# A change to a kernel

A Trainium2 kernel in Tile. Each change is traced through the code before it is run; then its result is given, and at the end why.

## The inputs

From the reference program:

~~~python
D_MODEL = 1024
BATCH = 1
SEQ = 256
DEPTH = 2
N_MIXERS = 2
HEAD_DIM = 64
N_HEADS = D_MODEL // HEAD_DIM
MIX_WIDTH = N_HEADS * HEAD_DIM
N_KV_A = max(1, N_HEADS // 8)
N_KV_B = max(1, N_HEADS // 4)
WINDOW = 128
MOBA_BLOCK = 256
MOBA_TOPK = 3
MOBA_Q_CHUNK = 16
ROPE_THETA = 10000.0
NORM_EPS = 1e-5
NEG = -1e30
N_LAYERS_A = (DEPTH + 1) // 2
N_LAYERS_B = DEPTH // 2
IN_A = 2 * MIX_WIDTH + 2 * N_KV_A * HEAD_DIM
IN_B = 2 * MIX_WIDTH + 2 * N_KV_B * HEAD_DIM
N_ATTN_HEADS = 8
N_KV_HEADS = 2
GQA_GROUP = N_ATTN_HEADS // N_KV_HEADS
ATTN_WIDTH = N_ATTN_HEADS * HEAD_DIM
KV_WIDTH = N_KV_HEADS * HEAD_DIM
ROPE_DIM = HEAD_DIM // 4
ROPE_THETA_2 = 500000.0
DILATED_PATTERNS = ((128, 1), (512, 4), (2048, 16))
ATTN_BLOCK = 128
SSM_HEAD_DIM = 64
SSM_HEADS = 16
SSM_INNER = SSM_HEADS * SSM_HEAD_DIM
SSM_GROUPS = 2
D_STATE = 128
CONV_WIDTH = 4
CHUNK = 128
CONV_CH = SSM_INNER + 2 * SSM_GROUPS * D_STATE
MIX_WIDTH_2 = ATTN_WIDTH + SSM_INNER
Q_END = ATTN_WIDTH
def setup_inputs(seed=0):
    out = dict(first_inputs(seed))
    for name, value in second_inputs(seed + 1).items():
        if name != "x":
            out[name + "_2"] = value
    return out
def setup_inputs(seed=0):
    import zlib
    import numpy as np
    out = dict(_drawn_inputs(seed))
    spreads = {}
    factors = {'norm_g': 4.859,
     'conv_b_2': 4.152,
     'ssm_norm_2': 2.849,
     'norm_ffn_2': 3.151,
     'final_norm_2': 2.86}
    for name, (base, spread) in spreads.items():
        noise = np.random.default_rng([zlib.crc32(name.encode()), seed]).standard_normal(out[name].shape)
        drawn = base * np.exp(spread * noise) if base else spread * noise
        out[name] = __import__('jax').numpy.asarray(drawn.astype(out[name].dtype))
    for name, factor in factors.items():
        out[name] = (out[name] * factor).astype(out[name].dtype)
    return out
~~~

## The kernel

This version passes the check below. Parts that the changes do not touch are left out, as marked.

~~~python
import math
from contextlib import ExitStack
import numpy as np
import concourse.bacc as bacc
import concourse.bass as bass
import concourse.tile as tile
from concourse import mybir
from concourse.bass_utils import run_bass_kernel_spmd
F32 = mybir.dt.float32
F32R = mybir.dt.float32r
BF16 = mybir.dt.bfloat16
I32 = mybir.dt.int32
AF = mybir.ActivationFunctionType
OP = mybir.AluOpType
P = 128
S = 256
D = 1024
KT = 8
EPS = 1e-5
BIG = 1e30
FFN = 2816
KF = FFN // P
HALF = float(np.float32(0.5))
V_NG = 0
V_FG = V_NG + 16
V_NM = V_FG + 8
V_NF = V_NM + 16
V_SN = V_NF + 16
V_DS = V_SN + 16
V_CB = V_DS + 16
V_CW = V_CB + 24
V_SK = V_CW + 96
V_DB = V_SK + 16
V_AL = V_DB + 32
NV = V_AL + 32
C_ID = 0
C_L = C_ID + P
C_U = C_L + P
C_MA = C_U + P
C_MB = C_MA + 384
C_MD = C_MB + 384
C_T1 = C_MD + 384
C_IV = C_T1 + 4 * S
C_SG = C_IV + 1
C_S3 = C_SG + 1
C_S4 = C_S3 + 16
NCST = C_S4 + 16
TWO_PI = 2.0 * math.pi
MAGIC = 12582912.0
PHASES = ["a", "b", "m0", "f0", "m1", "f1", "end"]
class Engine:
    def __init__(self, build, name, real):
        self.build, self.ename, self.real = build, name, real
    def __getattr__(self, op):
        fn = getattr(self.real, op)
        if op == "dma_start":
            return fn
        def call(*args, **kw):
            self.build.account(self.ename, op, args, kw)
            return fn(*args, **kw)
        return call
class Engines:
    def __init__(self, build, nc):
        self.sync = nc.sync
        self.tensor = Engine(build, "PE", nc.tensor)
        self.vector = Engine(build, "DVE", nc.vector)
        self.scalar = Engine(build, "ACT", nc.scalar)
        self.gpsimd = Engine(build, "POOL", nc.gpsimd)
class Chain:
    def __init__(self, gen, ready):
        self.gen = gen
        self.ready = ready
        self.last = {}
class Timed(dict):
    def __init__(self, build):
        super().__init__()
        self.build = build
        self.at = {}
    def __setitem__(self, key, value):
        super().__setitem__(key, value)
        self.at[key] = self.build.cur.ready
class Build:
    LAG = 1
    PAIR = 500.0
    LEAD = 60
    WMIN = 12
    SPARE = 10
    RAW = 6
    CHUNK = 4
    PAGES = 64
    URGENT = 5
    HOP = dict(PE=210.0, DVE=140.0, ACT=150.0, POOL=200.0)
    AHEAD = 500.0
    HEAD_A = 1500.0
    HEAD_B = 1500.0
    HEAD_0 = 1500.0
    HEAD_1 = 700.0
    CALM_H = 2500.0
    CALM_D = 3200.0
    CALM_R = 1500.0
    ORDER_A = "q0 q3 kv q1 q2 z3 z0 z1 z2"
    ORDER_B = "q3 v q0 k q1 z0 q2 z1 z2 z3"
# ... lines 103 to 106 left out
    CUT_A = ((0, 4), (4, 8))
    CUT_B = ((0, 4), (4, 8))
    WIDE = 4
    TAP = 0.0
    XG = 800.0
    RES = 1
    CUT_IN = 4
    SWAP = 100.0
    WARM = 13
    CAPS_AB = 6
    HOLD = "ao", "bo", "fo0", "mo0", "mo1"
    AMPLE = 16
    SLACK = 2000.0
    HOLD_K = 3
    WHOLE = dict()
    TURN = 95.0
    JOINT = dict(a=3, b=3, m0=0, m1=1)
    CUT_T = 10
    CAPS = {'mm': 5, 'sc': 3, 'tr': 2, 'pv': 2}
    def __init__(self, ctx, tc, io):
# ... lines 127 to 135 left out
        def pool(name, bufs, **kw):
            return ctx.enter_context(tc.tile_pool(name=name, bufs=bufs, **kw))
# ... lines 138 to 146 left out
        self.banks = [0.0] * 8
        self.used = dict(mm=0, sc=0, tr=0, pv=0)
        self.sides = []
        self.ups = self.raws = 0
# ... lines 151 to 155 left out
        self.res = Timed(self)
# ... lines 157 to 166 left out
    def name(self, s):
        self.n += 1
        return f"{self.phase}__{s}{self.n}"
    def f(self, shape=(P, 2, S), n="f"):
        self.live += 1
        self.most = max(self.most, self.live)
        return self.fp.tile(list(shape), F32, tag="f", name=self.name(n))
    def drop(self, n=1):
        self.live -= n
    def r(self, shape=(P, 2, S)):
        self.live += 1
        self.most = max(self.most, self.live)
        return self.fp.tile(list(shape), F32R, tag="f", name=self.name("r"))
    def xr(self):
        return self.xp.tile([P, 2, 2, S], F32R, tag="x", name=self.name("x"))
    def small(self, n=2):
        return self.sp.tile([P, n], F32, tag=f"s{n}", name=self.name("s"), bufs=24)
    def bank(self, kind, shape):
        return self.pp.tile(list(shape), F32, tag="b", name=self.name("p"))
# ... lines 186 to 234 left out
    def go(self, gen):
        self.sides.append(Chain(gen, self.cur.ready))
    def until(self, cond):
        while not cond():
            yield "poll"
    def calm(self, ns):
        while max(self.clk["DVE"], self.clk["ACT"]) > self.clk["PE"] + ns:
            yield "poll"
    def bank_at(self, kind, n=1):
        if n > 1:
            if self.used[kind] + n > self.CAPS_AB or len(self.banks) < n:
                return None
            return sorted(self.banks)[n - 1]
        if self.used[kind] >= self.CAPS[kind] or not self.banks:
            return None
        if kind == "mm" and self.used["mm"] >= 3 and len(self.banks) < 4:
            return None
        return min(self.banks)
    def grab(self, kind):
        self.banks.remove(min(self.banks))
        self.used[kind] += 1
    def take(self, kind):
        while self.bank_at(kind) is None or self.bank_at(kind) > self.clk["PE"]:
            yield "poll"
        self.grab(kind)
    def give(self, kind):
        self.banks.append(self.cur.ready)
        self.used[kind] -= 1
    def get(self, *keys):
        while not all(k in self.res for k in keys):
            yield "poll"
        self.cur.ready = max([self.cur.ready] + [self.res.at[k] for k in keys])
        if self.cur.ready > self.clk["PE"]:
            yield "wait"
    def step_sides(self):
        more = True
        nxt = []
        while more:
            more = False
            nxt = []
            for c in list(self.sides):
                if c.ready > self.clk["PE"]:
                    nxt.append(c.ready)
                    continue
                before = self.cur
                self.cur = c
                c.start = c.ready
                c.last = {}
                issued, many = self.count, len(self.sides)
                try:
                    r = next(c.gen)
                except StopIteration:
                    self.sides.remove(c)
                    r = "end"
                if r != "poll" or self.count != issued or len(self.sides) > many:
                    more = True
                self.cur = before
        return min(nxt) if nxt else None
    def seg(self, key, w, unit, k0, k1, kt, xkey, done, mode="T", page=False):
        for a in range(k0, k1, self.CHUNK):
            b = min(a + self.CHUNK, k1)
            n = self.planned.get(key, 0)
            self.planned[key] = n + b - a
            self.plan.append(dict(key=key, w=w, unit=unit, k0=a, k1=b, xkey=xkey, done=done,
                                  mode=mode, phase=self.phase, page=page, first=n == 0, last=n + b - a == kt))
    def plan_tokens(self, key, w, kt, cut):
        late = {}
        for half in range(2):
            for a in range(0, kt, 2):
                for a, b in ((a, a + 2),):
                    stay = half and a >= cut
                    self.plan.append(dict(key=(key, half), w=w, unit=half, k0=a, k1=b, xkey=key, mode="tok2", page=False,
                                          phase=self.phase, first=a == 0, last=b == kt, blocks=(0,) if stay else (0, 1),
                                          keep=stay, parts=late if stay else {}))
        self.plan.append(dict(key=(key, 1), k0=cut, k1=kt, xkey=key, mode="tok2", phase=self.phase, first=False,
                              last=True, blocks=(1,), keep=False, parts=late, again=True, unit=1))
    def feed_dma(self):
        s = self.plan[self.dma_i]
        before = self.cur
# ... lines 314 to 317 left out
        else:
            s["raw"] = self.wraw.tile([P, n, 2 * S if s["mode"] == "tok2" else S], F32, tag="raw", name=self.name("raw"))
# ... lines 320 to 330 left out
    def feed(self):
# ... lines 332 to 337 left out
        while self.cast_i < self.dma_i and self.cast_slot < self.slot + self.LEAD:
# ... lines 339 to 365 left out
            hi = self.fp.tile(shape, F32R, tag="f", name=self.name("hi"))
# ... lines 367 to 369 left out
            else:
                lo = self.fp.tile(shape, F32R, tag="f", name=self.name("lo"))
# ... lines 372 to 391 left out
    def slot_ready(self):
        s = self.plan[self.seg_i]
        k = s["k0"] + self.seg_k
        if (s["xkey"], k) not in self.x or k not in s.get("parts", ()):
            return None
        t = max(self.x.at[s["xkey"], k], s["parts"][k][2])
        if s["first"] and self.seg_k == 0:
            b = self.bank_at("mm", 2 if s["mode"] in ("AB", "tok2") else 1)
            if b is None:
                return None
            t = max(t, b)
        return t
    def emit_tokens(self, s, k, hi, lo, xh, xl):
        nc = self.nc
        if s["first"] and self.seg_k == 0:
            for b in range(2):
                self.grab("mm")
                ps = self.bank("mm", (P, 512))
                self.units[s["key"] + (b,)] = ps
                for i in range(4):
# ... lines 412 to 432 left out
    def emit_slot(self):
# ... lines 434 to 436 left out
        k = s["k0"] + self.seg_k
        first = s["first"] and self.seg_k == 0
        last = s["last"] and k + 1 == s["k1"]
        hi, lo, at = s["parts"][k]
# ... lines 441 to 443 left out
        if s["mode"] == "tok2":
            self.emit_tokens(s, k, hi, lo, xh, xl)
            return
        if first:
            self.grab("mm")
            if s["mode"] == "AB":
                self.grab("mm")
                ps = [self.bank("mm", (P, 2, S)) for i in range(2)]
            elif s["mode"] == "dt":
                ps = self.bank("mm", (32, S))
            else:
                ps = self.bank("mm", (P, 2, S))
            self.units[s["key"]] = ps
        ps = self.units[s["key"]]
        if s["unit"] == 3 and s["xkey"] in self.HOLD and s["last"] and k + self.HOLD_K >= s["k1"]:
            self.hold = True
        if s["mode"] == "dt":
            for i, x in enumerate((xh, xl)):
                nc.tensor.matmul(ps, hi, x, start=first and i == 0, stop=last and i == 1,
                                 skip_group_check=True)
        for m in range(0 if s["mode"] == "dt" else 2):
            c = slice(m * P, (m + 1) * P)
            if s["mode"] == "whole":
                nc.tensor.matmul(ps[:, m, :], hi[:, c], xx, start=first and m == 0, stop=last, skip_group_check=True)
                continue
            if s["mode"] == "AB":
                nc.tensor.matmul(ps[m], hi[:, c], xx, start=first, stop=False, skip_group_check=True)
                nc.tensor.matmul(ps[m][:, 1, :], lo[:, c], xh, start=False, stop=last, skip_group_check=True)
                continue
# ... lines 473 to 477 left out
            for i, (a, b) in enumerate(trio):
                nc.tensor.matmul(out, a, b, start=first and m == 0 and i == 0,
                                 stop=last and i == 2, skip_group_check=True)
        self.seg_k += 1
# ... lines 482 to 513 left out
    def setup(self):
        nc, io = self.nc, self.io
        self.cst = self.cp.tile([P, NCST], F32, name="cst")
        self.vec = self.cp.tile([P, NV], F32, name="vec")
        self.ident = self.cst[:, C_ID:C_ID + P]
        self.t1 = self.cst[:, C_T1:C_T1 + 4 * S].rearrange("p (t s) -> p t s", s=S)
        self.ones = self.cp.tile([P, 2], F32, name="ones")
        nc.gpsimd.memset(self.ones, 1.0)
        self.mhalf = self.cp.tile([P, 2], F32, name="mhalf")
        nc.gpsimd.memset(self.mhalf, -0.5)
        self.cold = self.cp.tile([P, 2], F32, name="cold")
        self.warm = self.cp.tile([P, S], BF16, name="warm")
        self.tc.nc.vector.memset(self.warm, 0.0)
        ps = self.bank("mm", (P, S))
        for i in range(self.WARM):
            self.tc.nc.tensor.matmul(ps, self.warm[:, 0:P], self.warm, start=True, stop=True)
    def setup_late(self):
        nc = self.nc
        self.nsk = self.cp.tile([P, 16], F32, name="nsk")
        nc.vector.tensor_scalar(self.nsk, self.vec[:, V_SK:V_SK + 16], -1.0, None, op0=OP.mult)
        self.vec2 = self.cp.tile([P, 120], F32, name="vec2")
        nc.vector.tensor_scalar(self.vec2, self.vec[:, V_CB:V_CB + 120], HALF, None, op0=OP.mult)
        self.gfm = self.cp.tile([P, KT], F32, name="gfm")
        nc.vector.tensor_mul(self.gfm, self.vec[:, V_FG:V_FG + KT], self.vec[:, V_NM:V_NM + KT])
        self.ea = self.cp.tile([P, 32], F32, name="ea")
        nc.scalar.activation(self.ea, self.vec[:, V_AL:V_AL + 32], AF.Exp)
        self.t2 = self.cp.tile([P, 4, S], F32, name="t2")
        self.identr = self.cp.tile([P, P], F32R, name="identr")
        nc.scalar.activation(self.identr, self.ident, AF.Copy)
        self.negr = self.cp.tile([P, P], F32R, name="negr")
        nc.scalar.activation(self.negr, self.cst[:, C_L:C_L + P], AF.Copy, scale=-BIG)
        self.sel = self.cp.tile([P, 16], BF16, name="sel")
        nc.scalar.activation(self.sel, self.cst[:, C_S3:C_S3 + 16], AF.Copy)
        yield 1
    def v(self, off, i):
        return self.vec[:, off + i:off + i + 1]
    def rotary_tables(self):
        nc = self.nc
        yield from self.get(("k", "b"))
        posi = self.fp.tile([P, S], I32, tag="f", name="posi")
        self.load(posi, self.io["pos"], 1024)
        yield "wait"
        ang = self.f((P, S), n="ang")
        nc.vector.tensor_copy(ang, posi)
        nc.vector.tensor_scalar(ang, ang, self.cst[:, C_IV:C_IV + 1], None, op0=OP.mult)
        yield 1
        c1 = 6.28125
        c2 = float(np.float32(1.93500518798828125e-3))
        c3 = float(np.float32(TWO_PI - c1 - c2))
        lim = float(np.nextafter(np.float32(math.pi), np.float32(0)))
        rs = []
        for quarter, shift in ((0.25, math.pi / 2), (0.0, 0.0)):
            kk = self.f((P, S), n="kk")
            nc.vector.tensor_scalar(kk, ang, float(np.float32(1.0 / TWO_PI)), quarter, op0=OP.mult, op1=OP.add)
            nc.vector.tensor_scalar(kk, kk, MAGIC, None, op0=OP.add)
            nc.vector.tensor_scalar(kk, kk, MAGIC, None, op0=OP.subtract)
            yield 1
            rr = self.f((P, S), n="rr")
            nc.vector.scalar_tensor_tensor(rr, kk, -c1, ang, op0=OP.mult, op1=OP.add)
            nc.vector.scalar_tensor_tensor(rr, kk, -c2, rr, op0=OP.mult, op1=OP.add)
            yield 1
            nc.vector.scalar_tensor_tensor(rr, kk, -c3, rr, op0=OP.mult, op1=OP.add)
            if shift:
                nc.vector.tensor_scalar(rr, rr, float(np.float32(shift)), None, op0=OP.add)
            nc.vector.tensor_scalar(rr, rr, lim, -lim, op0=OP.min, op1=OP.max)
            rs.append(rr)
# ... lines 580 to 600 left out
    def columns(self, accs, ns):
# ... lines 602 to 611 left out
        ps = self.bank("tr", (P, 4))
# ... lines 613 to 620 left out
        if len(accs) == 2:
            t2 = self.small()
            nc.vector.tensor_scalar(t2, ps[:, 2:4], 1.0 / ns, None, op0=OP.mult)
        t = self.small()
        nc.vector.tensor_scalar(t, ps[:, 0:2], 1.0 / ns, EPS, op0=OP.mult, op1=OP.add)
        self.give("tr")
        rc = self.small()
        nc.gpsimd.tensor_tensor(rc, t, self.mhalf, op=OP.pow)
        cols.append(rc)
        if t2 is not None:
            yield 2
            nc.vector.tensor_mul(t2, t2, rc)
            nc.vector.tensor_mul(t2, t2, rc)
            nc.vector.tensor_scalar(t2, t2, EPS, None, op0=OP.add)
            r2 = self.small()
            nc.gpsimd.tensor_tensor(r2, t2, self.mhalf, op=OP.pow)
            yield 2
            rr = self.small()
            nc.vector.tensor_mul(rr, r2, rc)
            cols.append(rr)
        return cols
    def rows(self, rc, key, half=True):
        nc = self.nc
        yield from self.take("tr")
        pr = self.bank("tr", (P, S))
        for b in range(2):
            nc.tensor.transpose(pr[:, b * P:(b + 1) * P], rc[:, b:b + 1].to_broadcast([P, P]), self.ident)
        yield 1
        row = self.f((P, S), n="row")
        nc.vector.tensor_copy(row, pr)
        if half:
            rh = self.f((P, S), n="rowh")
            nc.vector.tensor_scalar(rh, pr, HALF, None, op0=OP.mult)
            self.res["rowh", key] = rh
        self.give("tr")
        if key in PHASES:
            i = PHASES.index(key)
            if i:
                self.drop(self.kept.pop(PHASES[i - 1], 0))
        self.keep(key, 2 if half else 1)
        self.res["row", key] = row
        self.res["rc", key] = rc
    def keep(self, key, n=1):
        self.kept[key] = self.kept.get(key, 0) + n
    def norm(self, accs, key, n=D, half=True):
        cols = yield from self.columns(accs, n)
        yield 2
        if len(cols) == 2:
            yield from self.rows(cols[1], key)
            yield from self.rows(cols[0], (key, "first"), half=False)
            self.keep(key, 1)
        else:
            yield from self.rows(cols[0], key, half)
    def spare(self, ns):
        now = self.cur.ready
        return max(self.clk["ACT"], now) + ns < max(self.clk["DVE"], now)
    def scaled(self, out, src, scale):
        act = self.cost("ACT", "activation", (out, src), dict(scale=scale))
        dve = self.cost("DVE", "tensor_scalar", (out, src), dict(scale=scale))
        if max(self.clk["ACT"], self.cur.ready) + act <= max(self.clk["DVE"], self.cur.ready) + dve:
            self.nc.scalar.activation(out, src, AF.Copy, scale=scale)
        else:
            self.nc.vector.tensor_scalar(out, src, scale, None, op0=OP.mult)
    def both(self, row):
        return row[:, None, :].to_broadcast([P, 2, S])
    def tables(self, base, row, key):
        nc = self.nc
        for i, n in ((1, "tk"), (0, "tq")):
            t = self.f(n=n)
            nc.vector.tensor_mul(t, base[:, 2 * i:2 * i + 2, :], self.both(row))
            self.res[n, key] = t
            self.keep(key)
            yield 1
    def rope(self, ps, nt, tab, mask, key, give=True):
        nc = self.nc
        rot, a = self.f((P, nt, S), n="rot"), self.f((P, nt, S), n="rope")
# ... lines 697 to 700 left out
        nc.vector.tensor_mul(a, ps, c)
        if give:
            self.give("mm")
        yield 1
        nc.vector.tensor_mul(rot, rot, s)
# ... lines 706 to 710 left out
        self.res[key] = a
    def v_tokens(self, ps, row, key):
# ... lines 713 to 724 left out
        nc.scalar.activation(vk, tr, AF.Copy)
        self.give("tr")
        self.res[key] = vk
    def kv_unit(self, key, base, mask):
        def done(ps):
            yield 1
            yield from self.get(("tk", key))
            row = self.res["row", key]
            yield from self.rope(ps[:, 0:1, :], 1, self.res["tk", key], mask, ("k", key), give=False)
            yield from self.v_tokens(ps[:, 1, :], row, ("v", key))
            self.give("mm")
        return done
    def q_unit(self, key, u, mask):
        def done(ps):
            yield 1
            yield from self.get(("tq", key))
            yield from self.rope(ps, 2, self.res["tq", key], mask, ("q", key, u))
        return done
    def gate_unit(self, key, u):
        def done(ps):
# ... lines 745 to 755 left out
            if not two:
                self.give("mm")
            yield self.LAG
            nc.scalar.activation(t, zh, AF.Tanh)
            yield self.LAG
            nc.vector.scalar_tensor_tensor(t, t, 1.0, zh, op0=OP.add, op1=OP.mult)
            self.drop()
            self.res["z", key, u] = t
        return done
    def scores(self, q, k, mask, sinks, key, last):
# ... lines 766 to 776 left out
        for hf, sc in enumerate(scs):
            self.go(self.head(sc, mask, sinks[hf], key + (hf,)))
            self.cur.ready = max(self.cur.ready, self.clk["PE"]) + self.PAIR
            yield "wait"
    def head(self, sc, mask, sink, key):
        nc = self.nc
        sm, pe = self.f((P, 384), n="sm"), self.f((P, 384), n="pe")
        mn, sums = self.small(), self.small()
        parts = ((0, slice(0, 128)), (1, slice(128, 384)))
        for i, c in parts:
            nc.vector.tensor_tensor_reduce(
                out=sm[:, c], in0=sc[:, c], in1=self.cst[:, mask + c.start:mask + c.stop], scale=1.0,
                scalar=(BIG if sink is None else self.nsk[:, sink:sink + 1]),
                op0=OP.add, op1=OP.min, accum_out=mn[:, i:i + 1])
        self.give("sc")
        yield self.LAG
        for i, c in parts:
            nc.scalar.activation(pe[:, c], sm[:, c], AF.Exp, bias=mn[:, i:i + 1], scale=-1.0,
                                 accum_out=sums[:, i:i + 1])
        if sink is not None:
            es = self.small()
            nc.scalar.activation(es, mn, AF.Exp, bias=self.vec[:, V_SK + sink:V_SK + sink + 1], scale=1.0)
        self.drop()
        yield self.LAG
        if sink is not None:
            nc.vector.tensor_add(sums, sums, es)
        inv = self.small()
        nc.vector.reciprocal(inv, sums)
        for i, c in parts:
# ... lines 806 to 815 left out
        self.scaled(pt, tr, 1.0)
        self.give("tr")
        self.res["pt", key] = pt
    def attention(self, key, units, kname, vcols, mask, sinks, finish):
        nc = self.nc
        for u in range(units):
            yield from self.get(("q", key, u), ("k", key), ("v", key))
            q = self.res["q", key, u]
            for j in range(2):
                self.go(self.scores(q[:, j, :], kname(u), mask,
                                    [None if sinks is None else sinks(u, j, hf) for hf in range(2)], (key, u, j), j == 1))
                self.cur.ready = max(self.cur.ready, self.clk["PE"]) + 2 * dict(a=self.HEAD_A, b=self.HEAD_B, m0=self.HEAD_0, m1=self.HEAD_1)[key]
                yield "wait"
                yield from self.calm(self.CALM_H)
                if u >= self.JOINT[key]:
# ... lines 831 to 867 left out
    def split_tiles(self, o, key, u):
        nc = self.nc
        xs = [self.r() for i in range(2)]
        for i, x in enumerate(xs):
            nc.scalar.activation(x[:, 0, :], o[:, i, :], AF.Copy)
        yield self.LAG
        for i, x in enumerate(xs):
            nc.vector.tensor_sub(x[:, 1, :], o[:, i, :], x[:, 0, :].bitcast(F32))
            self.x[key, 2 * u + i] = (x[:, 0, :], x[:, 1, :], x)
        self.drop()
    def joined(self, ps):
        nc = self.nc
        s = self.f(n="sum")
        for m in range(2):
            nc.scalar.activation(s[:, m, :], ps[m][:, 1, :], AF.Copy)
        yield 1
        for m in range(2):
            nc.vector.tensor_add(s[:, m, :], ps[m][:, 0, :], s[:, m, :])
            self.give("mm")
        return s
    def gated_finish(self, key, okey):
        def finish(u, po):
            yield from self.get(("z", key, u))
            o = self.f(n="o")
            self.nc.vector.tensor_mul(o, po, self.res["z", key, u])
            self.drop()
            self.give("pv")
            yield self.LAG
            yield from self.split(o, okey, u)
        return finish
    def out_unit(self, key, u, hkey, hnext, scale):
        def done(ps):
# ... lines 900 to 902 left out
            hn = self.hp.tile([P, 2, S], F32, tag="h", name=self.name("h"))
            if isinstance(ps, list):
                for m in range(2):
                    nc.vector.tensor_add(hn[:, m, :], ps[m][:, 1, :], self.res["h", hkey, u][:, m, :])
                for m in range(2):
                    nc.vector.tensor_add(hn[:, m, :], ps[m][:, 0, :], hn[:, m, :])
                    self.give("mm")
            else:
                nc.vector.tensor_add(hn, ps, self.res["h", hkey, u])
                self.give("mm")
            self.res["h", hnext, u] = hn
            yield 1
# ... lines 915 to 939 left out
    def plan_out(self, key, w, kt, cuts, hkey, hnext, scale):
        n = self.WIDE
        for a, b in cuts:
            whole = b <= self.WHOLE.get(key, 0)
            for u in range(n):
                self.seg((key, u), w, u, a, b, kt, key, self.out_unit(key, u, hkey, hnext, scale),
                         "whole" if whole else "T", page=whole)
        for u in range(n, 4):
            self.seg((key, u), w, u, 0, kt, kt, key, self.out_unit(key, u, hkey, hnext, scale))
# ... lines 949 to 965 left out
        def unit(i, done, mode="T"):
            lst.append((("a", i), w, i, "a", done, mode))
# ... lines 968 to 977 left out
        def side():
            yield from self.get(("row", "a"), "t1")
            yield from self.tables(self.t1, self.res["row", "a"], "a")
            yield from self.get(("v", "a"), ("k", "a"))
            k, v = self.res["k", "a"], self.res["v", "a"]
            yield from self.attention("a", 4, lambda u: k[:, 0, :], lambda u, b, hf: v[:, b, 64 * hf:64 * hf + 64],
                                      C_MA, lambda u, j, hf: 2 * u + j + 8 * hf, self.gated_finish("a", "ao"))
        self.go(side())
    def v_unit_tok(self, key):
        def done(ps):
            yield 1
            yield from self.get(("rc", key))
            rc = self.res["rc", key]
            vt = self.f(n="vt")
            for b in range(2):
                self.nc.scalar.activation(vt[:, b, :], ps[:, b, :], AF.Copy, scale=rc[:, b:b + 1])
            self.give("mm")
            self.keep(key)
            self.res["v", key] = vt
        return done
    def k_unit(self, key, mask):
        def done(ps):
            yield 1
            yield from self.get(("tk", key))
            yield from self.rope(ps, 2, self.res["tk", key], mask, ("k", key))
        return done
# ... lines 1004 to 1007 left out
        def unit(i, done, mode="T"):
            lst.append((("b", i), w, i, "b", done, mode))
# ... lines 1010 to 1014 left out
        def side():
            yield from self.get(("row", "b"))
            yield from self.tables(self.t1, self.res["row", "b"], "b")
            yield from self.get(("v", "b"), ("k", "b"))
            k, v = self.res["k", "b"], self.res["v", "b"]
            def vcols(u, b, hf):
                g = 2 * (u // 2) + hf
                return v[:, b, 64 * g:64 * g + 64]
            yield from self.attention("b", 4, lambda u: k[:, u // 2, :], vcols, C_MB, None,
                                      self.gated_finish("b", "bo"))
        self.go(side())
    def conv_unit(self, l, t0, key):
        def done(ps):
# ... lines 1028 to 1033 left out
            up = self.up.tile([P, 2, S + 4], F32, tag="u", name=self.name("u"))
            nc.gpsimd.memset(up[:, :, 0:3], 0.0)
            nc.vector.tensor_mul(up[:, :, 3:3 + S], ps, self.both(self.res["row", mk]))
            self.give("mm")
            yield self.LAG
            acc = self.f(n="acc")
            def wc(i, j):
                o = 24 + (l * 12 + t0 + i) * 4 + j
                return self.vec2[:, o:o + 1]
            for i in range(2):
                b = self.vec2[:, l * 12 + t0 + i:l * 12 + t0 + i + 1]
                nc.scalar.activation(acc[:, i, :], up[:, i, 3:3 + S], AF.Identity, bias=b, scale=wc(i, 3))
            yield self.LAG
            for j in range(3):
# ... lines 1048 to 1054 left out
                else:
                    for i in range(2):
                        nc.vector.scalar_tensor_tensor(acc[:, i, :], up[:, i, j:j + S], wc(i, j), acc[:, i, :],
                                                       op0=OP.mult, op1=OP.add)
                if j < 2:
                    yield 1
# ... lines 1061 to 1065 left out
            yield self.LAG
            nc.vector.scalar_tensor_tensor(t, t, 1.0, acc, op0=OP.add, op1=OP.mult)
            self.drop()
            if key[0] != "xs":
# ... lines 1070 to 1072 left out
    def t3(self):
        return self.sp.tile([P, 2, 16], F32, tag="t32", name=self.name("t"), bufs=12)
    def dt_unit(self, l):
        def done(ps):
# ... lines 1077 to 1080 left out
            nc.scalar.activation(dT, ps, AF.Copy)
            self.give("mm")
            yield 1
            yield from self.take("tr")
# ... lines 1085 to 1089 left out
            yield 1
            yield from self.get(("rc", mk))
            rc = self.res["rc", mk]
            d = self.t3()
            bias = self.vec[:, V_DB + 16 * l:V_DB + 16 * l + 16]
            for b in range(2):
                nc.vector.scalar_tensor_tensor(d[:, b, :], tr[:, b, :], rc[:, b:b + 1], bias, op0=OP.mult, op1=OP.add)
            self.give("tr")
            yield 1
            e = self.t3()
# ... lines 1100 to 1102 left out
            den, w, w2, s = self.t3(), self.t3(), self.t3(), self.t3()
            nc.vector.tensor_scalar(den, e, 2.0, None, op0=OP.add)
            nc.vector.reciprocal(den, den)
            yield 1
            nc.vector.tensor_mul(w, e, den)
            nc.vector.tensor_mul(w2, w, w)
            yield 1
            nc.vector.tensor_scalar(s, w2, 2.0 / 15, 2.0 / 13, op0=OP.mult, op1=OP.add)
            for c in (11, 9, 7, 5, 3, 1):
                nc.vector.tensor_mul(s, s, w2)
                yield 1
                nc.vector.tensor_scalar(s, s, 2.0 / c, None, op0=OP.add)
                yield 1
            nc.vector.tensor_mul(s, s, w)
            yield 1
            dt, a = self.t3(), self.t3()
            nc.vector.scalar_tensor_tensor(dt, d, 0.0, s, op0=OP.max, op1=OP.add)
            yield 1
            for b in range(2):
# ... lines 1122 to 1142 left out
            cb = self.sp.tile([P, S], BF16, tag="cs", name=self.name("cs"), bufs=2)
# ... lines 1144 to 1146 left out
            nc.vector.tensor_sub(rest[64:P], cs[64:P], cb[64:P])
            self.give("sc")
            yield 1
            nc.scalar.activation(cb[64:P], rest[64:P], AF.Copy)
# ... lines 1151 to 1155 left out
            bias = self.sp.tile([P, 3, 16], F32, tag="bias", name=self.name("bias"), bufs=2)
            nc.vector.tensor_scalar(bias[:, 0:2, :], ps2[:, 0:2, :], -1.0, None, op0=OP.mult)
            nc.vector.tensor_copy(bias[:, 2, :], ps2[:, 2, :])
            self.give("tr")
            self.res["a", l] = (cb, bias)
        return done
    def cb_chain(self, l):
# ... lines 1163 to 1165 left out
        for key, r, c in (("cb0", slice(0, P), slice(0, S)), ("cb1", slice(P, S), slice(P, S))):
# ... lines 1167 to 1174 left out
            nc.scalar.activation(cb, ps, AF.Copy)
            self.give("sc")
            self.res[key, l] = cb
    def decay(self, l, u, c):
# ... lines 1179 to 1186 left out
        ps = self.bank("sc", (P, 4, P))
# ... lines 1188 to 1204 left out
        ms.append((m, (f"cb{c}", l), slice(0, P), c))
        self.give("sc")
        for m, k, cols, i in ms:
            yield from self.get(k)
# ... lines 1209 to 1211 left out
    def state_inputs(self, l, u):
# ... lines 1213 to 1222 left out
        g = self.f((P, 2, 4, 64), n="xg")
        act = self.spare(self.XG)
        for c in range(2):
            if act:
                for h in range(4):
                    nc.scalar.activation(g[:, c, h, :], tr[:, c, h // 2, 64 * (h % 2):64 * (h % 2) + 64], AF.Copy,
                                         scale=dt[:, c, 4 * u + h:4 * u + h + 1])
                continue
            nc.vector.tensor_mul(g[:, c, :, :], tr[:, c, :, :].rearrange("p i (h d) -> p (i h) d", d=64),
                                 dt[:, c, 4 * u:4 * u + 4].unsqueeze(2).to_broadcast([P, 4, 64]))
        self.give("tr")
        self.res["xg", l, u] = g
        self.res["xd", l, u] = xu
    def scan_out(self, l, u):
        nc = self.nc
        mk, ok = f"m{l}", f"mo{l}"
        yield from self.get(*[("m", l, u, i) for i in range(3)], ("xg", l, u))
        xg = self.res["xg", l, u]
        ms = [self.res["m", l, u, i] for i in range(3)]
        yield 1
        yield from self.take("pv")
        po = self.bank("pv", (P, 2, S))
        for j in range(2):
            for part in range(3):
                for h in (2 * j, 2 * j + 1):
                    o = po[64 * (h % 2):64 * (h % 2) + 64, j, :]
                    args = ((o[:, 0:P], xg[:, 0, h, :], ms[0][:, h, :], True, True),
                            (o[:, P:S], xg[:, 0, h, :], ms[2][:, h, :], True, False),
                            (o[:, P:S], xg[:, 1, h, :], ms[1][:, h, :], False, True))[part]
                    nc.tensor.matmul(*args[:3], start=args[3], stop=args[4], skip_group_check=True)
        self.drop(4)
        yield from self.get(("xd", l, u))
        yield 1
        y = self.res["xd", l, u]
        for i in range(2):
            nc.vector.scalar_tensor_tensor(y[:, i, :], y[:, i, :], self.v(V_DS, 8 * l + 2 * u + i), po[:, i, :],
                                           op0=OP.mult, op1=OP.add)
        self.give("pv")
        yield from self.get(("z", mk, u))
        yield 1
        nc.vector.tensor_mul(y, y, self.res["z", mk, u])
        self.drop()
        yield self.LAG
        sq = self.f(n="sq")
        nc.scalar.activation(sq, y, AF.Square)
        self.res["y", l, u] = (y, sq)
        if u % 2 == 0:
            return
        yield self.LAG
        yield from self.get(("y", l, u - 1))
        nc.vector.tensor_add(sq, sq, self.res["y", l, u - 1][1])
        self.drop()
        yield from self.norm([sq], ("g", l, u // 2), 512, half=False)
        rw = self.res["row", ("g", l, u // 2)]
        for v in (u - 1, u):
            yield 1
            y = self.res["y", l, v][0]
            for i in range(2):
                nc.vector.scalar_tensor_tensor(y[:, i, :], y[:, i, :], self.v(V_SN, 8 * l + 2 * v + i), rw,
                                               op0=OP.mult, op1=OP.mult)
            self.go(self.split(y, ok, v + 2))
        self.drop(self.kept.pop(("g", l, u // 2)))
    def plan_m(self, l):
        w = self.io["w2"][l]
        mk, ok = f"m{l}", f"mo{l}"
        mask = [i + 8 if i < 8 else (i - 8 if i < 16 else i) for i in range(32)]
        units = {"kv": (0, self.kv_unit(mk, None, mask)), "q0": (1, self.q_unit(mk, 0, mask)),
                 "q1": (2, self.q_unit(mk, 1, mask)), "B": (3, self.conv_unit(l, 8, ("B", l))),
                 "C": (4, self.conv_unit(l, 10, ("C", l)))}
        for u in range(4):
            units[f"x{u}"] = (5 + u, self.conv_unit(l, 2 * u, ("xs", l, u)))
            units[f"z{u}"] = (9 + u, self.gate_unit(mk, u))
        lst = []
        for name in (self.ORDER_0, self.ORDER_1)[l].split():
            if name == "dt":
                lst.append(((mk, "dt"), self.io["wdt"][l], 0, mk, self.dt_unit(l), "dt"))
            else:
                i, done = units[name]
                lst.append(((mk, i), w, i, mk, done, "T"))
        self.plan_in(lst)
        def finish(u, po):
            o = self.f(n="o")
            self.nc.scalar.activation(o, po, AF.Copy)
            self.give("pv")
            yield self.LAG
            yield from self.split(o, ok, u)
        def side():
            if l == 0:
                yield from self.get("t2")
            yield from self.get(("row", mk))
            yield from self.tables(self.t2, self.res["row", mk], mk)
            yield from self.get(("v", mk), ("k", mk))
            k, v = self.res["k", mk], self.res["v", mk]
            yield from self.attention(mk, 2, lambda u: k[:, 0, :], lambda u, b, hf: v[:, b, 64 * hf:64 * hf + 64],
                                      C_MD, None, finish)
        def residual():
            yield from self.get(("row", (mk, "first")), *[("h", mk, u) for u in range(4)])
            rf = self.res["row", (mk, "first")]
            if self.RES is not None:
                yield from self.get(("xs", l, self.RES))
            for u in range(4):
                yield from self.calm(self.CALM_R)
                t = self.hp.tile([P, 2, S], F32, tag="h", name=self.name("h"))
                for i in range(2):
                    self.nc.vector.scalar_tensor_tensor(t[:, i, :], self.res["h", mk, u][:, i, :],
                                                        self.v(V_FG, 2 * u + i), rf, op0=OP.mult, op1=OP.mult)
                    yield 2
                self.res["h", "m0x", u] = t
        self.go(side())
        self.go(self.cb_chain(l))
        if l == 0:
            self.go(residual())
        for u in range(4):
            for c in range(2):
                self.go(self.decay(l, u, c))
            self.go(self.state_inputs(l, u))
            self.go(self.scan_out(l, u))
    def up_unit(self, l, u):
        def done(ps):
            nc = self.nc
            fk, ok = f"f{l}", f"fo{l}"
            yield 1
            t = yield from self.joined(ps)
            yield 1
            yield from self.get(("row", fk))
            nc.vector.tensor_mul(t, t, self.both(self.res["row", fk]))
            yield 1
            yield from self.get(("z", fk, u))
            nc.vector.tensor_mul(t, t, self.res["z", fk, u])
            self.drop()
            yield self.LAG
            yield from (self.split if l else self.split_tiles)(t, ok, u)
        return done
    def plan_f(self, l):
        fk = f"f{l}"
        lst = []
        for u in range(KF // 2):
            lst.append(((fk, "g", u), self.io["wg"][l], u, fk, self.gate_unit(fk, u), "AB"))
            lst.append(((fk, "u", u), self.io["wu"][l], u, fk, self.up_unit(l, u), "AB"))
        self.plan_in(lst)
    def final_gain(self):
        yield from self.get(("rc", "f1"))
        for half in range(2):
            t = self.f((P, 512), n="fg")
            self.load(t, self.io["fg"][:, 512 * half:512 * half + 512], 2048)
            self.res["fg", half] = t
    def last_sum(self, half, b, ps):
        nc = self.nc
        yield 1
        yield from self.get(("fg", half))
        sq, hg, ss = self.f((P, 512), n="sq"), self.f((P, 512), n="hg"), self.small(1)
        nc.scalar.activation(sq, ps, AF.Square, accum_out=ss)
        nc.vector.tensor_mul(hg, ps, self.res["fg", half])
        self.drop()
        self.give("mm")
        if half == 0:
            t = self.small(1)
            yield 1
            nc.vector.tensor_scalar(t, ss, 1.0 / D, EPS, op0=OP.mult, op1=OP.add)
            self.res["first", b] = (hg, t)
            return
        yield 1
        yield from self.get(("first", b))
        h0, t0 = self.res["first", b]
        t, rc = self.small(1), self.small(1)
        nc.vector.scalar_tensor_tensor(t, ss, 1.0 / D, t0, op0=OP.mult, op1=OP.add)
        nc.gpsimd.tensor_tensor(rc, t, self.mhalf[:, 0:1], op=OP.pow)
        yield 1
        c = 384
        nc.scalar.activation(h0[:, 0:c], h0[:, 0:c], AF.Copy, scale=rc)
        nc.vector.tensor_scalar(hg, hg, rc, None, op0=OP.mult)
        nc.sync.dma_start(out=self.io["out"][:, b, 512:1024], in_=hg)
        nc.vector.tensor_scalar(h0[:, c:512], h0[:, c:512], rc, None, op0=OP.mult)
        self.tc.nc.scalar.dma_start(out=self.io["out"][:, b, 0:512], in_=h0)
    def load(self, out, src, n, free=0.0):
        self.queue.dma_start(out=out, in_=src)
        self.dma_at = max(self.dma_at, max(self.clk["PE"], free) + 1600.0) + 0.355 * n + 30.0
        self.cur.ready = max(self.cur.ready, self.dma_at + 900.0)
    def load_x(self, t0, n):
        if t0 % 2 == 0:
            t = self.hp.tile([P, 2, S], F32, tag="h", name=self.name("h"))
            self.res["h", "a", t0 // 2] = t
            self.res["xs", "a", t0 // 2] = self.xr()
        i = t0 % 2
        self.load(self.res["h", "a", t0 // 2][:, i:i + n, :], self.io["x"][:, t0:t0 + n, :], 1024 * n)
        for t in range(t0, t0 + n):
            self.res["xt", t] = True
    def first_loads(self):
        c = self.cst
        sync, act = self.nc.sync, self.tc.nc.scalar
        self.queue = act
        self.load(self.vec[:, 0:16], self.io["vec"][:, 0:16], 64)
        self.feed_dma()
        self.queue = sync
        self.load_x(0, 1)
        self.feed_dma()
        act.activation(self.cold, self.warm[:, 0:2], AF.Copy)
        for t0, n in ((1, 1), (2, 2), (4, 2), (6, 2)):
            self.load_x(t0, n)
            self.feed_dma()
            self.feed_dma()
        self.load(c[:, 0:C_MA], self.io["cst"][:, 0:C_MA], 4 * C_MA)
        self.load(self.vec[:, 16:NV], self.io["vec"][:, 16:NV], 4 * (NV - 16))
        self.res["consts"] = True
        self.feed_dma()
        self.load(c[:, C_T1:NCST], self.io["cst"][:, C_T1:NCST], 4 * (NCST - C_T1))
        self.load(c[:, C_MA:C_MA + 384], self.io["cst"][:, C_MA:C_MA + 384], 4 * 384)
        self.res["t1"] = True
        self.feed_dma()
        for x in (C_MB, C_MD):
            self.load(c[:, x:x + 384], self.io["cst"][:, x:x + 384], 4 * 384)
        self.cur.ready = 0.0
    def first_split(self, t):
        nc = self.nc
        yield from self.get(("xt", t))
        h = self.res["h", "a", t // 2][:, t % 2, :]
        x = self.res["xs", "a", t // 2][:, :, t % 2, :]
        xh, xl = x[:, 0, :], x[:, 1, :]
        nc.scalar.activation(xh, h, AF.Copy, scale=self.v(V_NG, t))
        yield 1
        nc.vector.scalar_tensor_tensor(xl, h, self.v(V_NG, t), xh.bitcast(F32), op0=OP.mult, op1=OP.subtract)
        self.x["a", t] = (xh, xl, x)
    def start(self):
        for t in range(KT):
            self.go(self.first_split(t))
        for u in range(4):
            yield from self.until(lambda: ("a", 7) in self.x)
            self.go(self.squares(self.res["h", "a", u], "a", u))
        yield from self.get("consts")
        yield from self.setup_late()
    def run(self):
        nc, io = self.nc, self.io
        self.setup()
        self.go(self.start())
        self.phase = "a"
        self.plan_a()
        self.phase = "ao"
        self.plan_out("ao", io["wo"][0], KT, self.CUT_A, "a", "b", lambda u: dict(off=V_NG + KT))
        self.go(self.rotary_tables())
        self.phase = "b"
        self.plan_b()
        self.phase = "bo"
        self.plan_out("bo", io["wo"][1], KT, self.CUT_B, "b", "m0", lambda u: dict(off=0, g=self.gfm))
        for l in range(2):
            self.phase = f"m{l}"
            self.plan_m(l)
            self.phase = f"mo{l}"
            self.plan_out(f"mo{l}", io["wo2"][l], 12, (self.CUT_0, self.CUT_1)[l], "m0x" if l == 0 else "m1", f"f{l}",
                          lambda u, l=l: dict(off=V_NF + KT * l))
            self.phase = f"f{l}"
            self.plan_f(l)
            self.phase = f"fo{l}"
            if l:
                self.plan_tokens("fo1", io["wd1"], KF, self.CUT_T)
                self.go(self.final_gain())
                continue
            for u in range(4):
                done = self.out_unit("fo0", u, "f0", "m1", lambda u: dict(off=V_NM + KT))
                self.seg(("fo0", u), io["wd"], u, 0, KF, KF, "fo0", done, "AB")
        self.first_loads()
        self.run_plan()
def _units(w, cols):
    k = w.shape[0]
    t = w[:, cols].reshape(k // P, P, -1, 256)
    return np.ascontiguousarray(t.transpose(2, 1, 0, 3))
def _feat(v):
    return v.reshape(-1, P).T
def _constants():
    f = np.float32
    c = np.zeros((P, NCST), f)
    i = np.arange(P)
    c[:, C_ID:C_ID + P] = np.eye(P)
    c[:, C_L:C_L + P] = i[:, None] > i[None, :]
    c[:, C_U:C_U + P] = i[:, None] <= i[None, :]
    q = np.concatenate([np.arange(0, 128)[:, None] + np.zeros((1, 128), int),
                        np.arange(128, 256)[:, None] + np.zeros((1, 256), int)], axis=1)
    k = np.concatenate([np.arange(128), np.arange(256)])[None, :] + 0 * q
    d = q - k
    c[:, C_MA:C_MA + 384] = np.where((d >= 0) & (d < 128), 0.0, BIG)
    c[:, C_MB:C_MB + 384] = np.where(d >= 0, 0.0, BIG)
    mult = ((d >= 0) & (d <= 128)).astype(int) + ((d >= 0) & (d % 4 == 0)) + ((d >= 0) & (d % 16 == 0))
    c[:, C_MD:C_MD + 384] = np.where(mult > 0, -np.log(np.maximum(mult, 1).astype(np.float64)), BIG)
    p = np.arange(P)
    dim = np.array(HEAD_PERM)[p % 64]
    inv = np.power(f(10000.0), (-np.arange(0, 64, 2, dtype=f) / f(64))).astype(f)
    ang = (np.arange(S, dtype=f)[None, :] * inv[dim % 32][:, None]).astype(f)
    cos, sin = np.cos(ang).astype(f), np.sin(ang).astype(f)
    sin = np.where(dim[:, None] < 32, -sin, sin)
    t = np.stack([cos * f(-0.125), sin * f(-0.125), cos, sin], axis=1)
    c[:, C_T1:C_T1 + 4 * S] = t.reshape(P, -1)
    inv2 = np.power(f(500000.0), (-np.arange(0, 16, 2, dtype=f) / f(16))).astype(f)
    c[:, C_IV] = np.where(p % 64 < 16, inv2[p % 8], 0.0)
    c[:, C_S4:C_S4 + 16] = p[:, None] % 16 == np.arange(16)[None, :]
    c[:, C_S3:C_S3 + 16] = (p[:, None] % 32 == np.arange(16)[None, :]) & (p[:, None] // 32 != 1)
    c[:, C_SG] = np.where(p % 64 < 8, -1.0, 1.0)
    return c
HEAD_PERM = list(range(0, 16)) + list(range(32, 48)) + list(range(16, 32)) + list(range(48, 64))
def _head_cols(base, heads, perm=None):
    perm = list(range(64)) if perm is None else perm
    return [base + 64 * h + d for h in heads for d in perm]
def _pack(a):
    pa = [h for j in range(8) for h in (j, 8 + j)]
    pb = [h for j in range(4) for h in (j, 4 + j)] + [h for j in range(4) for h in (8 + j, 12 + j)]
    pd = [h for j in range(4) for h in (j, 4 + j)]
    cols_a = (_head_cols(1024, (0, 1), HEAD_PERM) + list(range(1152, 1280)) + _head_cols(0, pa, HEAD_PERM)
              + _head_cols(1280, pa))
    cols_b = (_head_cols(1024, range(4), HEAD_PERM) + list(range(1280, 1536)) + _head_cols(0, pb, HEAD_PERM)
              + _head_cols(1536, pb))
    cols_2 = (list(range(512, 768)) + _head_cols(0, pd) + list(range(2816, 3328)) + list(range(1792, 2816))
              + list(range(768, 1792)))
    every = list(range(D))
    io = {}
    io["x"] = np.ascontiguousarray(a["x"][0].T.reshape(KT, P, S).transpose(1, 0, 2))
# ... lines 1536 to 1548 left out
    io["wd1"] = np.ascontiguousarray(a["w_down_2"][1].reshape(KF, P, 2, 512).transpose(2, 1, 0, 3))
    io["fg"] = np.ascontiguousarray(np.broadcast_to(a["final_norm_2"].reshape(1, D), (P, D)))
    vec = np.empty((P, NV), np.float32)
    vec[:, V_NG:V_NG + 16] = _feat(a["norm_g"])
# ... lines 1553 to 1566 left out
def build(tc, io):
    with ExitStack() as ctx:
        ctx.enter_context(tc.manual_schedule())
        b = Build(ctx, tc, io)
        b.run()
        return b
def kernel(**inputs):
    a = {k: np.asarray(v) for k, v in inputs.items()}
    arrays = _pack(a)
    nc = bacc.Bacc("TRN2", target_bir_lowering=False, num_devices=1)
    io = {k: nc.dram_tensor(k, v.shape, mybir.dt.from_np(v.dtype), kind="ExternalInput").ap()
          for k, v in arrays.items()}
    io["out"] = nc.dram_tensor("out", (P, 2, D), F32, kind="ExternalOutput").ap()
    with tile.TileContext(nc) as tc:
        build(tc, io)
    r = run_bass_kernel_spmd(nc, [arrays], core_ids=[0])
    o = r.results[0]["out"]
    return np.ascontiguousarray(o.transpose(1, 0, 2).reshape(1, S, D))
~~~

## The check

Each version is built for the chip and then run in the instruction-level simulator with its race detector on. The run must end, and the outputs must be finite and agree with the reference within bounds. A version can fail by a data race, a semaphore race, a deadlock, NaN or inf, wrong values, a read of memory that it has not written, or a refusal by the build. The simulator fills memory that was never written with NaN and refuses most reads of bytes that still belong to an earlier tile. Tile gives a tile its slot at its first write; tiles of one tag take their slots in the order in which the code first writes them, while other ready work may be reordered; a deadlock over slots is found when the kernel is built. The race detector takes semaphore waits and drains, with what follows from them, as order. Queue order serves between TensorE's matmuls and transposes, except in the row-tile case below; on another engine it does not order a compute instruction's write after an earlier compute instruction's read, whatever the distance. It also counts as data races, when nothing orders them, two engines on one PSUM bank and 32-partition quadrant, reads included; two matmuls from different row tiles of one tiling mode into one bank and quadrant; and two Pool instructions in which different Q7 cores both read or both write the same 16 partitions, the cores being counted from each operand's start partition. A wait on an engine's compute instruction covers its earlier compute instructions. Most reads of SBUF or PSUM bytes last written under another tensor's name are refused, padding included.

## Change 1, to the kernel above

~~~diff
--- before.py
+++ after.py
@@ -1365,6 +1365,8 @@
         for half in range(2):
             t = self.f((P, 512), n="fg")
             self.load(t, self.io["fg"][:, 512 * half:512 * half + 512], 2048)
+            yield "wait"
+            self.nc.vector.tensor_scalar(t, t, float(D) ** 0.5, None, op0=OP.mult)
             self.res["fg", half] = t
     def last_sum(self, half, b, ps):
         nc = self.nc
@@ -1372,22 +1374,24 @@
         yield from self.get(("fg", half))
         sq, hg, ss = self.f((P, 512), n="sq"), self.f((P, 512), n="hg"), self.small(1)
         nc.scalar.activation(sq, ps, AF.Square, accum_out=ss)
+        if half == 0:
+            nc.vector.tensor_mul(hg, ps, self.res["fg", half])
+            self.drop()
+            self.give("mm")
+            t = self.small(1)
+            yield 1
+            nc.vector.tensor_scalar(t, ss, EPS * D, None, op0=OP.add)
+            self.res["first", b] = (hg, t)
+            return
+        yield from self.get(("first", b))
+        h0, t0 = self.res["first", b]
+        rc = self.small(1)
+        t = self.small(1)
+        nc.vector.tensor_add(t, ss, t0)
+        nc.gpsimd.tensor_tensor(rc, t, self.mhalf[:, 0:1], op=OP.pow)
         nc.vector.tensor_mul(hg, ps, self.res["fg", half])
         self.drop()
         self.give("mm")
-        if half == 0:
-            t = self.small(1)
-            yield 1
-            nc.vector.tensor_scalar(t, ss, 1.0 / D, EPS, op0=OP.mult, op1=OP.add)
-            self.res["first", b] = (hg, t)
-            return
-        yield 1
-        yield from self.get(("first", b))
-        h0, t0 = self.res["first", b]
-        t, rc = self.small(1), self.small(1)
-        nc.vector.scalar_tensor_tensor(t, ss, 1.0 / D, t0, op0=OP.mult, op1=OP.add)
-        nc.gpsimd.tensor_tensor(rc, t, self.mhalf[:, 0:1], op=OP.pow)
-        yield 1
         c = 384
         nc.scalar.activation(h0[:, 0:c], h0[:, 0:c], AF.Copy, scale=rc)
         nc.vector.tensor_scalar(hg, hg, rc, None, op0=OP.mult)
~~~

### Trace

1. Hunks, in order.
   - `final_gain`: adds `yield "wait"` and an in-place DVE `tensor_scalar(t, t, float(D) ** 0.5, ...)` on each `fg` tile ([128, 512] F32, tag "f", 2048 bytes per partition) before it is published as `self.res["fg", half]`.
   - `last_sum`, half 0: the same multiply, `drop` and `give("mm")`, moved under `if half == 0:`. The small statistic becomes `ss + EPS * D`.
   - `last_sum`, half 1: the wait for `("first", b)` comes before the gain multiply. `t` becomes `tensor_add(t, ss, t0)`, followed by the Pool `pow`, then the multiply into `hg`, `drop` and `give("mm")`. Two `yield 1` are gone.

2. Are the values still those of the reference? Before, `t0 = ss0/1024 + 1e-5`, `t = ss1/1024 + t0` and `rc = t ** -0.5`. Now `t0 = ss0 + 0.01024` and `t = ss1 + ss0 + 0.01024`, which is 1024 times the old `t`. So the new `rc` is the old one divided by 32. The gain tile is multiplied by `float(1024) ** 0.5 = 32.0`, an exact power of two. The product `ps * fg * 32 * rc/32` equals the old one up to rounding in the sums and in `pow`. EPS enters once, in half 0 only, as before.

3. Does each output half receive the factor 32 exactly once? `for half in range(2)` makes two separate tiles, each loaded once from `io["fg"]` and scaled once. Trip 0 covers columns 0 to 511 and trip 1 columns 512 to 1023. Each `res["fg", half]` is read for b = 0 and b = 1, always after the scaling was traced, because the key is set on the line after it. Half 0's `hg` is kept as `h0` and later multiplied by `rc` in two pieces, 0:384 on ACT and 384:512 on DVE. Half 1's `hg` is multiplied by `rc` whole. All 1024 columns receive both factors once, so the arithmetic closes.

4. Is the in-place scaling ordered after the DMA? The DMA is issued by `self.queue.dma_start(out=out, in_=src)` and writes `t` under its own tile. The DVE instruction reads and writes the same tile, so Tile records the RAW and WAW dependencies and emits the wait on the DMA's completion semaphore. The Trainium skill's DMA page says only the full increment means that the data has landed, which is the count such a wait uses. The `yield "wait"` is not the synchronisation. In-place fp32 with identical access patterns has no partial overlap, so the 2-port-mode hazard of shifted operands does not arise.

5. Can that new DVE instruction block the queue for ever? It waits for a DMA, and the DMA waits for a tag "f" slot and for its turn on the queue. `rotary_tables` has the same shape: `self.load(posi, ...)`, `yield "wait"`, then a DVE read. That alone proves nothing about this place, so the dependencies matter: the DMA is traced before the DVE instruction, and its inputs are a DRAM tensor and a slot. The slot-count logic of `feed_dma` and `run_plan` is left out and is not guessed at. Nothing printed makes the DMA depend on anything traced after the scaling. No cycle is shown.

6. Can `final_gain` be left unresumed? `load` sets `cur.ready` to `dma_at + 900.0`, and `step_sides` skips the chain until the PE clock reaches it, returning `min(nxt)` as the next time. The chain begins at `("rc", "f1")`, with the gate and up units of `f1` and then `fo1` still ahead, so PE work advances the clock. `last_sum` takes the gain only through `get(("fg", half))`, so a late gain delays it without exposing an unscaled tile. Closed by that `get`.

7. Does half 1 waiting for `("first", b)` while holding PSUM banks make a cycle? Half 0's `last_sum` for b needs its `ps` and `("fg", 0)`. It gives its bank before `yield 1`, then sets `("first", b)`, and asks nothing of half 1. Half 1 grabs two "mm" banks by `grab("mm")` and holds them slightly longer. `plan_tokens` puts half 0's segments before half 1's, and the last plan entry (blocks `(1,)`, `again`) uses half 1's banks already taken. No later phase needs banks. The wait runs one way, so it closes.

8. Does the later first write of half 1's `hg` disturb slots? `sq` is first written by the ACT Square and `hg` by the multiply after the `get`. Slots go by first write, so other chains' tag "f" tiles may be written between the two. The number of tiles is unchanged: `fg`, `sq` and `hg` existed before, and the same `self.drop()` follows. `sq` has no reader after the Square. `h0` belongs to half 0 and is already written. Tag "s1" has `bufs=24`; two half-0 chains take `ss` and `t`, and two half-1 chains take `ss`, `rc` and `t`, 10 tiles in all. The new order adds no live tile beyond the old peak in these chains.

9. PSUM: the Square on ACT and `tensor_mul(hg, ps, ...)` on DVE read the same [128, 512] bank, which the PSUM page of the Trainium skill counts as a collision if simultaneous, reads included. Tile's bank tracker serialises two engines on one bank of one tensor. In half 1 the multiply is now further behind the Square, and `give("mm")` still follows both reads. A later user of the bank is ordered by the tile release on all accessors.

10. Operand rules: `tensor_add(t, ss, t0)` has two [128, 1] F32 SBUF inputs starting at partition 0, hence one quadrant. `ss` comes from `accum_out=ss` on ACT and `t0` from DVE in half 0. Pool `pow` reads `t` and `mhalf[:, 0:1]`, both SBUF. Pool has no PSUM operand. `tensor_mul` has one PSUM input only. All are legal.

11. Do the removed `yield 1` lines guard anything? They are only turns of the tracing generator. After `pow`, DVE runs `tensor_mul(hg, ...)`, ACT scales `h0` with `rc`, and DVE scales `hg` with `rc`. The cross-engine reads of `rc` and the same-engine reads of `t` and `hg` are tile accesses with generated semaphores. The output DMAs follow the scaling of `hg` and both pieces of `h0` the same way.

12. Weighing: no fault was followed to a failure. The riskiest new access is the in-place DVE scaling of a DMA-loaded gain tile; it is closed by Tile's dependency on `t` and by publishing `self.res["fg", half] = t` only afterwards. The residual doubt lies in the left-out scheduling lines, with slots in tag "f" as the place where a deadlock could hide. The forecast is a pass.

Verdict before the run: it passes the check (chance of passing: 92 in 100).

### Result

The version passed the check.

## Why change 1 passed

A near version was refused by the build:

~~~text
AssertionError: tensor_scalar on nc.gpsimd: op0=add and op1=pow must each be one of bypass, add, subtract, mult, max, min, is_equal, is_gt, is_ge, is_le, is_lt, the Pool engine's TENSOR_SCALAR op set (neuron-cc: NCC_IXCG966 "Instruction engine check failed (Pool)"; a bit-vector op pair is a Vector-engine-only form there, NCC_IBIR766). not_equal and the bit-vector ops run on nc.vector.tensor_scalar; divide, pow, mod and abs_max on neither engine's tensor_scalar
  line 499, in run_plan: nxt = self.step_sides()
  line 285, in step_sides: r = next(c.gen)
  line 1389, in last_sum: nc.gpsimd.tensor_scalar(rc, ss, t0, -0.5, op0=OP.add, op1=OP.pow)
  line 60, in call: return fn(*args, **kw)
~~~

From that version to this one:

~~~diff
--- before.py
+++ after.py
@@ -1387,5 +1387,7 @@
         h0, t0 = self.res["first", b]
         rc = self.small(1)
-        nc.gpsimd.tensor_scalar(rc, ss, t0, -0.5, op0=OP.add, op1=OP.pow)
+        t = self.small(1)
+        nc.vector.tensor_add(t, ss, t0)
+        nc.gpsimd.tensor_tensor(rc, t, self.mhalf[:, 0:1], op=OP.pow)
         nc.vector.tensor_mul(hg, ps, self.res["fg", half])
         self.drop()
~~~

The change rescales the final norm. The statistic becomes `ss0 + EPS * D + ss1`, which is 1024 times the old one, so `rc` is the old value divided by 32. The line `self.nc.vector.tensor_scalar(t, t, float(D) ** 0.5, None, op0=OP.mult)` puts 32 back, once per gain tile, before `self.res["fg", half] = t` releases it to `last_sum`. Values therefore agree up to rounding.

The place that could most easily break is how `rc` is formed. The near version fused the sum and the power into `nc.gpsimd.tensor_scalar(rc, ss, t0, -0.5, op0=OP.add, op1=OP.pow)`. The build refused it: the message lists the op set of the Pool engine's `tensor_scalar`, and `pow` is not in it, nor allowed on the Vector engine's. That rule comes from the message.

This version splits the work. `nc.vector.tensor_add(t, ss, t0)` makes the sum, and `nc.gpsimd.tensor_tensor(rc, t, self.mhalf[:, 0:1], op=OP.pow)` takes the power in the form that the earlier kernel already used. `self.mhalf` is filled with -0.5 in `setup`. All its operands are in SBUF. Tile's dependencies on `t` and `rc` order the Vector, Pool and Scalar accesses.

On a chip. No chip run of this version is shown, and a pass in the simulator leaves that open.

The trace in hindsight. The forecast was right. Step 10 decided it: `tensor_add` on two SBUF columns, and `pow` as a two-tensor Pool instruction on `t` and `mhalf`. It did not say that the instruction form is what makes `pow` acceptable, which is the near version's fault. Steps 2 and 3 close the values: 1024, 32 and one EPS recount correctly.

Step 8 holds: half 1's `hg` is now first written after the `get`, and half 1's `ps` and gain are held across it, but no tile is added to the old peak; its "10 tiles in all" is right (2 × 2 + 2 × 3). Step 11 is false where it counts `t` among the "same-engine reads": half 1's `t` is written by the Vector engine and read by Pool, so that read is a cross-engine one, which Tile orders as well.

Steps 5 and 7 leaned on left-out scheduling; the pass settles both doubts for this build.

To carry over. When a change fuses a power into another instruction or splits it out, check the op against the set that the engine accepts for that instruction form: here `pow` passes as Pool `tensor_tensor` and is refused in `tensor_scalar`.
